# A change to a kernel

A Trainium2 kernel in raw Bass. Each change is traced through the code before it is run; then its result is given, and at the end why.

## The inputs

From the reference program:

~~~python
D_MODEL = 1024
BATCH = 1
SEQ = 256
DEPTH = 1
CHUNK = 64
Q_BLOCK = 128
RMS_EPS = 1e-6
ROPE_THETA = 10000.0
MAX_STREAM_OFFSET_CHUNKS = 512
DA_HEADS = 8
DA_HEAD_DIM = 64
DA_QK_WIDTH = DA_HEADS * 2 * DA_HEAD_DIM
DA_V_DIM = 2 * DA_HEAD_DIM
DA_V_WIDTH = DA_HEADS * DA_V_DIM
MLA_HEADS = 8
MLA_Q_RANK = 384
MLA_KV_RANK = 256
MLA_NOPE_DIM = 128
MLA_ROPE_DIM = 64
MLA_V_DIM = 128
MLA_QK_DIM = MLA_NOPE_DIM + MLA_ROPE_DIM
MLA_V_WIDTH = MLA_HEADS * MLA_V_DIM
IN_SPLITS = (DA_QK_WIDTH, DA_QK_WIDTH, DA_V_WIDTH, MLA_Q_RANK, MLA_KV_RANK, MLA_ROPE_DIM,
             D_MODEL, D_MODEL)
IN_COLS = sum(IN_SPLITS)
D_FF = ((8 * D_MODEL // 3 + 255) // 256) * 256
RET_HEADS = 8
RET_QK_DIM = 64
RET_V_DIM = 128
DSA_HEADS = 8
DSA_HEAD_DIM = 64
DSA_KV_LATENT = 128
IDX_HEADS = 8
IDX_DIM = 64
IDX_TOPK = 256
N_BUCKETS = 32
MAX_DISTANCE = 128
N_GROUPS = 4
EXPERTS_PER_GROUP = 4
N_EXPERTS = N_GROUPS * EXPERTS_PER_GROUP
EXPERT_FF = 256
EXPERT_TOPK = 2
MOE_BLOCK = 4096
def setup_inputs(seed=0):
    out = dict(first_inputs(seed))
    for name, value in second_inputs(seed + 1).items():
        if name != "x":
            out[name + "_2"] = value
    return out
def setup_inputs(seed=0):
    import zlib
    import numpy as np
    out = dict(_drawn_inputs(seed))
    spreads = {}
    factors = {'q_a_norm': 6.802,
     'kv_a_norm': 4.676,
     'b_ada_2': 8.0,
     'norm_mix_g_2': 5.597,
     'ret_gn_g_2': 8.0,
     'dsa_kv_norm_g_2': 8.0,
     'rel_bias_2': 6.849,
     'b_gate_2': 8.0,
     'norm_ffn_g_2': 5.275,
     'b_group_router_2': 8.0,
     'b_expert_router_2': 8.0}
    for name, (base, spread) in spreads.items():
        noise = np.random.default_rng([zlib.crc32(name.encode()), seed]).standard_normal(out[name].shape)
        drawn = base * np.exp(spread * noise) if base else spread * noise
        out[name] = __import__('jax').numpy.asarray(drawn.astype(out[name].dtype))
    for name, factor in factors.items():
        out[name] = (out[name] * factor).astype(out[name].dtype)
    return out
~~~

## The kernel

This version passes the check below. Parts that the changes do not touch are left out, as marked.

~~~python
from contextlib import ExitStack
import numpy as np
import concourse.bass as bass
from concourse import mybir
F32 = mybir.dt.float32
F32R = mybir.dt.float32r
I32 = mybir.dt.int32
ALU = mybir.AluOpType
ACT = mybir.ActivationFunctionType
AX = mybir.AxisListType
P = 128
D = 1024
S = 256
NT = S // P
# ... lines 15 to 17 left out
W = 512
# ... lines 19 to 24 left out
EPS = 1e-6
# ... lines 26 to 28 left out
QR, KVR, ROPE, NOPE = 384, 256, 64, 128
MLA_QK = NOPE + ROPE
# ... lines 31 to 33 left out
EW = 256
N_FFN = DFF // EW
N_EXP = 16
# ... lines 37 to 45 left out
TWO_PI_PARTS = (6.28125, 0.0019350051879882812, 3.01991598819e-07)
ROUND = 12582912.0
SM_DA, SM_CQ, SM_CKV, SM_LT, SM_B, SM_END = 0, 128, 512, 768, 896, 916
JOBS = [("x1", D, EPS, 2, 2), ("cq", QR, EPS, 2, 2), ("ckv", KVR, EPS, 2, 2)]
JOBS += [(f"da{n}", 2 * DA_HD, EPS, 2, 2) for n in range(HEADS)]
JOBS += [("wo.0", D, EPS, 2, 1), ("wo.1", D, EPS, 2, 1), ("x2", D, EPS, 2, 2)]
# ... lines 52 to 58 stand in the diff
IDX_FILL = [1] * 5 + [0] * 3
RET_FILL = [1] * 9
DSA_FILL = [2, 1, 0, 1, 0, 2, 1, 1, 1, 1]
ROTATED_AT = (3, 5)
KEY_ROTATED_AT = (2, 4)
# ... lines 64 to 70 left out
def shape_constants():
    c = np.zeros((P, C_END + X_END), np.float32)
    c[:, C_ID:C_ID + P] = np.eye(P, dtype=np.float32)
    k = np.arange(P)[:, None]
    q = np.arange(S)[None, :]
    d0 = np.abs(q - k).astype(np.float32)
    d0[(k // CHUNK) > (q // CHUNK)] = 1e30
    c[:, C_DIST:C_DIST + S] = d0
    d1 = np.abs(q[:, :P] - k).astype(np.float32)
    d1[(k // CHUNK) > (q[:, :P] // CHUNK)] = 1e30
    c[:, C_DIST + S:C_DIST + SC_W] = d1
    half = np.arange(32, dtype=np.float32)
    f2 = np.power(np.float32(10000.0), -(half * np.float32(2.0)) / np.float32(64)).astype(np.float32)
    for t in range(NT):
        ang = (np.arange(P, dtype=np.float32) + np.float32(t * P))[:, None] * f2[None, :]
        c[:, C_COS2 + 32 * t:C_COS2 + 32 * t + 32] = np.cos(ang.astype(np.float64))
        c[:, C_SIN2 + 32 * t:C_SIN2 + 32 * t + 32] = np.sin(ang.astype(np.float64))
    inv = np.float32(1.0) / np.power(np.float32(10000.0), half * np.float32(2.0 / 64)).astype(np.float32)
    c[:, C_FREQ:C_FREQ + 32] = inv
    c[:, C_W4:C_W4 + 4] = np.arange(4, 0, -1)
    c[:, C_W16:C_W16 + 16] = np.arange(16, 0, -1)
    x = c[:, C_END:]
    x[:, X_BEFORE:X_BEFORE + P] = np.triu(np.ones((P, P), np.float32), 1)
    x[:, X_COUNT:X_COUNT + P] = np.arange(P)
    x[:, X_COEF:X_COEF + 30] = np.array([row for _, row in CHOICES], np.float32).ravel()
    x[:, X_BASE:X_BASE + 10] = [base for base, _ in CHOICES]
    rel = np.arange(REL_W) - (S - 1)
    nb = BUCKETS // 2
    n = np.abs(rel)
# ... lines 100 to 195 left out
AHEAD = 6
# ... lines 197 to 200 left out
def down_unit(p):
    return U_MOE + 4 if p == 0 else N_UNITS - 2 if p == N_EXP - 1 else gate_up_unit(p + 1) + 4
# ... lines 203 to 232 left out
class Counted:
    def __init__(self, engine, done):
        self.engine, self.done, self.n = engine, done, 0
    def __call__(self, instruction):
        self.mark(instruction)
        self.wait()
# ... lines 239 to 241 left out
    def wait(self):
        self.engine.wait_ge(self.done, self.n)
def two_blocks(nc, ins, consts, one_hot_d, small_d, lambda_d, router_d, rel_rows, out):
    ctx = ExitStack()
    with ctx:
        homes = {}
        def sb(name, shape, dt=F32):
# ... lines 249 to 267 left out
        mod = sb("mod", [P, 6 * D])
        rows = sb("rows", [P, 4, D])
# ... lines 270 to 283 left out
        act_junk = idk_t[:, :].bitcast(mybir.dt.bfloat16)
# ... lines 285 to 303 left out
        xn, _ = carve(0, NT, D)
# ... lines 305 to 341 left out
        y_first = [mod[:, 4 * D:5 * D], rows[:, 0, :]]
# ... lines 343 to 367 left out
        y_bank = [[lin[:, 2, :], lin[:, 3, :]], [sco[:, 0, :], sco[:, 1, :]]]
# ... lines 369 to 374 left out
        def st(name, a=0, n=None):
            at, size = cols[name]
            return stat[:, at + a:at + (size if n is None else a + n)]
# ... lines 378 to 390 left out
        def ss(name, a):
            return stat[:, jobs[name][1] + a:jobs[name][1] + a + 1]
        def rstd(name, t):
            if name not in jobs:
                name, t = f"{name}.{t}", 0
            at = jobs[name][1] + jobs[name][4] + t
            return stat[:, at:at + 1]
# ... lines 398 to 400 left out
        used = sem("units_used")
# ... lines 402 to 407 left out
        rows_in = [sem(f"rows{r}_landed") for r in range(3)]
# ... lines 409 to 430 left out
        sq_act = sem("squares_by_act")
# ... lines 432 to 440 left out
        x_ready = sem("residual_updated")
        xn_ready = sem("normalised_rows_ready")
# ... lines 443 to 472 left out
        gates_known = sem("gates_known")
        y_first_done = sem("first_expert_sums_ready")
        y_first_out = sem("first_expert_sums_gated")
# ... lines 476 to 488 left out
        y_done = sem("expert_sums_ready")
# ... lines 490 to 492 left out
        stored = sem("output_stored")
# ... lines 494 to 521 left out
        def _(sp):
            def free_slot(u, shift=0, looped=False):
                if u >= NSLOT or looped:
                    sp.wait_ge(lo_ready, u - NSLOT + 1 + shift)
            def load(name, col=None, shift=0, first=None, looped=False, parts=None):
                weight, c0, width, nk = LOADS[name]
                u = BLOCKS[name][1] if first is None else first
                src = k_tiles(weight)
                for part in range(-(-nk // UK)):
# ... lines 531 to 545 left out
                    sp.dma_start(dst, src[:, part * UK:part * UK + n, where]).then_inc(landed[u % NSLOT], 16)
                    u += 1
            def load_slice(u, e, down, shift=0):
                if not down:
                    for half in range(2):
                        for w in ("w_ffn_gate", "w_ffn_up"):
                            free_slot(u, shift)
                            src = k_tiles(w)[:, 4 * half:4 * half + 4, bass.ds(e * EW, EW)]
# ... lines 554 to 556 left out
                else:
                    for k in range(2):
                        free_slot(u, shift)
                        src = ins["w_ffn_down"][0, bass.ds(e * EW + k * P, P), :]
                        sp.dma_start(raw[:, u % NSLOT, :], src).then_inc(landed[u % NSLOT], 16)
# ... lines 562 to 577 left out
            def free_raw(u):
# ... lines 579 to 581 left out
                if before < U_MOE:
                    sp.wait_ge(lo_ready, before + 1)
                else:
                    sp.wait_ge(used, before + 1)
            def load_gate_up(p, e):
                u = gate_up_unit(p)
                for half in range(2):
                    for w in ("w_exp_gate_2", "w_exp_up_2"):
                        free_raw(u)
                        src = ins[w][0, bass.ds(e, 1)].rearrange("e (k p) n -> p (e k) n", p=P)
                        sp.dma_start(raw_tiles(u)[:, 0, :].rearrange("p (k n) -> p k n", k=4),
                                     src[:, 4 * half:4 * half + 4, :]).then_inc(landed[RAW_AT[u][0]], 16)
                        u += 1
            def load_down(p, e):
                u = down_unit(p)
                for k in range(2):
                    free_raw(u)
                    src = ins["w_exp_down_2"][0, bass.ds(e, 1)].rearrange("e f n -> (e f) n")
                    sp.dma_start(raw_tiles(u)[:, 0, :], src[k * P:(k + 1) * P, :]).then_inc(landed[RAW_AT[u][0]], 16)
                    u += 1
            def load_experts():
                load_gate_up(0, 0)
                sp.wait_ge(evac["dve"], BLOCKS["gt3"][4])
                load_down(0, 0)
                sp.wait_ge(scored, 3 * HEADS)
                sp.wait_ge(used, BLOCKS["xo1"][1])
                sp.wait_ge(xn_ready, 3 * NT)
                sp.wait_ge(bases_ready, 1)
# ... lines 610 to 623 left out
            sp.dma_start(cst[:, 0:P], consts[:, 0:P]).then_inc(ident_in, 16)
            sp.dma_start(x[:, 0, :], ins["x"][0, 0:P, :]).then_inc(x_in[0], 16)
# ... lines 626 to 628 left out
            sp.dma_start(x[:, 1, :], ins["x"][0, P:S, :]).then_inc(x_in[1], 16)
            load("in0", parts=(2, 3))
            load("in1")
            with sp.Fori(1, 2) as i:
                for j in range(2):
                    load("in0", i * (2 * W) + j * W, i * 8, BLOCKS["in0"][1] + 4 * j, True)
            def load_early(n):
                if n == 0:
                    sp.wait_ge(rows_used, 1)
                if n == 1:
                    sp.wait_ge(roped_qk, 1)
                if n >= 3:
                    sp.wait_ge(ada_done, n - 2)
                c = slice(n // DK * D, (n // DK + 1) * D)
                sp.dma_start(early_slots[n % 3], ins["w_ada_2"][0, n % DK * P:(n % DK + 1) * P, c])\
# ... lines 644 to 650 left out
            sp.dma_start(rows[:, 1, :], row_source("ln_mix_post")).then_inc(rows_in[1], 16)
            load("wo0")
            sp.wait_ge(ada_done, 2 * DK)
            sp.dma_start(rows[:, 2, :], row_source("ln_ffn_pre")).then_inc(rows_in[2], 16)
            sp.dma_start(rows[:, 3, :], row_source("ln_ffn_post")).then_inc(rows_in[2], 16)
            load("wo1")
            load_mlp("FFN", N_FFN)
            with sp.Fori(0, 3) as i:
# ... lines 659 to 662 left out
            sp.wait_ge(rows_used, 4)
            gate_src = bass.AP(ins["b_gate_2"].tensor, 0, [[0, P], [1, 2 * D]])
            sp.dma_start(rows[:, 2:4, :].rearrange("p a n -> p (a n)"), gate_src).then_inc(rows_in[2], 16)
            for n in range(4):
                load(f"gt{n}")
            sp.wait_ge(rows_used, 5)
            sp.dma_start(rows[:, 0, :], row_source("norm_ffn_g_2")).then_inc(rows_in[0], 16)
            sp.dma_start(rows[:, 1, :], row_source("norm_final_g_2")).then_inc(rows_in[1], 16)
            for name in ("ro0", "ro1", "do0", "do1", "xo0", "xo1"):
                load(name)
# ... lines 673 to 681 stand in the diff
            n = groups * 64
            by_cos = temp[:, 0, 0:n].rearrange("p (g a n) -> p g a n", g=groups, a=2)
            by_sin = temp[:, 1, 0:n].rearrange("p (g a n) -> p g a n", g=groups, a=2)
            step.mark(engine.tensor_tensor(by_cos, v, over(cos, groups, 2), ALU.mult))
            step.mark(engine.tensor_tensor(by_sin[:, :, 0, :], v[:, :, 1, :], over(nsin, groups), ALU.mult))
            step(engine.tensor_tensor(by_sin[:, :, 1, :], v[:, :, 0, :], over(sin, groups), ALU.mult))
            step(engine.tensor_tensor(v if out is None else out, by_cos, by_sin, ALU.add))
        @block.gpsimd
        def _(pool):
            step = Counted(pool, pool_step)
            step(pool.memset(st("neg_half"), -0.5))
            pool.memset(ones[:, :], 1.0).then_inc(mod_clear, 1)
            def clear_rows(n, c):
                pool.memset(mod[:, c], 0.0).then_inc(mod_clear, 1)
                pool.wait_ge(mod_clear, n)
                pool.dma_start(mod[0:1, c], ins["b_ada_2"][:, c]).then_inc(bias_in, 16)
# ... lines 698 to 715 left out
            def norm_job(name):
# ... lines 717 to 721 left out
                else:
                    pool.wait_ge(sq_act, n_act)
# ... lines 724 to 758 left out
            def ada_early(n):
# ... lines 760 to 767 left out
                pool.tensor_tensor(acc, acc, early_slots[n % 3], ALU.add).then_inc(ada_done, 1)
# ... lines 769 to 778 left out
            pool.dma_start(rows[:, 0, :], row_source("norm_mix_g_2")).then_inc(pool_rows_in[0], 16)
            pool.dma_start(rows[:, 1, :], row_source("ret_gn_g_2")).then_inc(pool_rows_in[1], 16)
# ... lines 781 to 786 left out
            pool.wait_ge(x_ready, 2 * NT)
# ... lines 788 to 808 left out
            for h in range(HEADS):
# ... lines 810 to 813 left out
                pool.tensor_tensor(b[:, P:SC_W], rel_b[h], sel_mask[:, P:SC_W], ALU.add).then_inc(bm_ready, 1)
# ... lines 815 to 819 left out
        def _(act):
            split_at = [0]
            unit_at = [0]
            sq_at = [0]
            def split(u, shift=0, looped=False):
                if u >= U_MOE:
# ... lines 826 to 830 left out
                    if n == 2:
                        act.wait_ge(used, HI_AT[u + 1][1] + 1)
                    act.activation(hi_tiles(u, n), raw_tiles(u, n), ACT.Copy).then_inc(hi_ready, n)
# ... lines 834 to 836 left out
                if u >= NSLOT or looped:
                    act.wait_ge(used, u - NSLOT + 1 + shift)
                act.activation(w_hi[:, s, :], raw[:, s, :], ACT.Copy).then_inc(hi_ready, 1)
            def split_to(n):
                while split_at[0] < min(n, N_UNITS):
                    split(split_at[0])
                    split_at[0] += 1
# ... lines 844 to 854 left out
            def evacuate(name):
                number, u0, units, _, _ = BLOCKS[name]
                act.wait_ge(used, u0 + units)
# ... lines 858 to 872 left out
                for t in range(NT):
                    if kind == "in" and n >= 8:
                        c = (n - 8) * W
                        i = act.activation(gate1[:, t, c:c + W], lin[:, bank + t, :], ACT.Tanh,
                                           scale=st("half_r", t, 1))
                    elif kind == "in" and n < 6:
                        i = act.activation(qkv[:, t, n * W:(n + 1) * W], lin[:, bank + t, :], ACT.Copy,
                                           scale=rstd("x1", t))
# ... lines 881 to 891 left out
            def gate_tanh(name):
# ... lines 893 to 895 left out
                act.activation(g, g, ACT.Tanh, scale=0.5).then_inc(tanh_ready, 1)
            def block_loop(first, pairs, target, scale=lambda t: 1.0, start=None):
                number, u0, units, _, _ = BLOCKS[first]
                assert u0 + LEAD <= split_at[0] <= u0 + 4 and unit_at[0] == u0
                def pair(i, looped):
                    for j in range(2):
# ... lines 902 to 907 left out
                        act.wait_ge(used, i * 8 + (u0 + 4 * j + 4))
                        act.nop()
                        bank = 2 * ((number + j) % 2)
                        for t in range(NT):
                            e = act.activation(target[:, t, bass.ds(i * (2 * W) + j * W, W)],
                                               lin[:, bank + t, :], ACT.Copy, scale=scale(t))
# ... lines 914 to 921 left out
            def turned_hi(name, hi, k0, nk):
                act.wait_ge(turned, TURNS[name][0] + 1)
                src = bank_of(name)[:, 0:nk * S].rearrange("p (k n) -> p k n", k=nk)
                act.activation(hi[:, k0:k0 + nk, :], src, ACT.Copy).then_inc(turn_hi, 1)
            def rows_hi(label, t, scale=1.0):
                for g in (2 * t, 2 * t + 1):
                    act.wait_ge(turned, TURNS[f"{label}.{g}"][0] + 1)
                    act.activation(a_hi[:, 4 * (g % 2):4 * (g % 2) + 4, t * P:(t + 1) * P],
                                   bank_of(f"{label}.{g}").rearrange("p (k n) -> p k n", k=4), ACT.Copy, scale=scale)\
                        .then_inc(turn_hi, 1)
            def turned_copy(name, targets):
                act.wait_ge(turned, TURNS[name][0] + 1)
# ... lines 934 to 948 stand in the diff
                    act.wait_ge(mixed, n - 1)
                for j in range(comps):
                    for t in range(NT):
                        c = slice(0, P) if t == 0 else slice(P, SC_W)
                        k = 4 * (n % 2) + 2 * t + j
                        dst = probs[:, n % 2, j, c]
                        if comps == 2:
                            src = sco[:, j, c]
                        elif n < 2 * HEADS:
                            src = sco[:, n % 2, c]
                        else:
                            src = dst
                        i = act.activation(dst, src, ACT.Exp, bias=st("nmax", k, 1), accum_out=st("rsum", k, 1))
# ... lines 962 to 966 left out
            def gained_hi(g):
                act.wait_ge(turned, TURNS[f"x1.{g}"][0] + 1)
                for k in range(4):
                    kt = 4 * (g % 2) + k
                    i = act.activation(a_hi[:, kt, g // 2 * P:(g // 2 + 1) * P], bank_of(f"x1.{g}")[:, k * P:(k + 1) * P],
                                       ACT.Copy, scale=gain_col[:, kt:kt + 1])
                i.then_inc(turn_hi, 1)
            act.wait_ge(pool_step, 1)
            act.activation(st("route", 30, 1), st("neg_half", 0, 1), ACT.Copy)
# ... lines 976 to 982 left out
            squares("x1", [x[:, t, :] for t in range(NT)])
            gained_hi(2)
            gained_hi(3)
            def start_step(k):
                if k == 3:
                    act.wait_ge(consts_in, 96)
                    act.activation(c_col[:, :], probs[:, 0, 0, 0:DK], ACT.Silu).then_inc(silu_c, 1)
                    act.activation(router_hi[:, :, :], router[:, :, :], ACT.Copy).then_inc(route_hi, 1)
# ... lines 991 to 994 left out
                if k == 4:
                    act.wait_ge(lam_in, 1)
                    act.activation(st("lam", 2, 2), st("lam", 0, 2), ACT.Exp).then_inc(lam_exp, 1)
# ... lines 998 to 1015 left out
            def shift_copied(n0, n1):
                for n in range(n0, n1):
                    act.wait_ge(shift_summed, n + 1)
                    act.activation(mod[:, n * W:(n + 1) * W], sco[:, n % 2, :], ACT.Copy).then_inc(shift_out, 1)
# ... lines 1020 to 1044 left out
            scale = MLA_QK ** -0.5
# ... lines 1046 to 1081 left out
            act.wait_ge(used, u_next)
# ... lines 1083 to 1088 left out
            act.wait_ge(x_ready, NT)
            squares("x2", [x[:, t, :] for t in range(NT)])
            def silu_step(scale, u_end, shift=0):
                act.wait_ge(used, u_end + shift)
                for t in range(NT):
                    act.activation(act_s[:, t, :], lin[:, t, 0:EW], ACT.Silu, scale=scale(t)).then_inc(silud, 1)
# ... lines 1095 to 1131 left out
            act.wait_ge(used, u_next)
            squares("ffn.1", [sco[:, 0:2, :]])
            act.wait_ge(x_ready, NT + 1)
# ... lines 1135 to 1138 left out
            for n in range(2):
                act.wait_ge(early_summed, n + 1)
                act.activation(mod[:, (6 + n) * W:(7 + n) * W], lin[:, n, :], ACT.Copy).then_inc(early_out, 1)
            act.wait_ge(x_ready, NT + 2)
# ... lines 1143 to 1222 left out
            act.wait_ge(used, BLOCKS["xo1"][1])
            split_to(u_next + 2)
            act.wait_ge(x_ready, 2 * NT + 1)
# ... lines 1226 to 1228 left out
            act.wait_ge(x_ready, 2 * NT + 2)
# ... lines 1230 to 1233 left out
            act.wait_ge(xn_ready, 3 * NT)
            for t in range(NT):
                act.activation(xn_hi[:, t, :], xn[:, t, :], ACT.Copy).then_inc(rows_hi_ready, 1)
            def first_silu(t):
                if t == 0:
                    act.wait_ge(first_rows, 6)
                else:
                    act.wait_ge(used, gate_up_unit(0) + 4)
                act.activation(act_s[:, t, :], lin[:, t, 0:EW], ACT.Silu).then_inc(silud, 1)
            def first_turn_hi(t):
                act.wait_ge(turned, TURNS[("moe0", "moe0b")[t]][0] + 1)
                c = slice(t * P, (t + 1) * P)
                act.activation(b_hi[:, 0:2, c], turn[:, 0, :].rearrange("p (k n) -> p k n", k=2)[:, :, c], ACT.Copy)\
                   .then_inc(turn_hi, 1)
            def expert_silu(p):
                act.wait_ge(used, gate_up_unit(p) + 4)
                for t in range(NT if dense(p) else 1):
                    act.activation(act_s[:, t, :], lin[:, t, 0:EW], ACT.Silu).then_inc(silud, 1)
            def expert_hi(p):
                act.wait_ge(turned, TURNS[f"moe{p}"][0] + 1)
                n = S if dense(p) else P
                act.activation(b_hi[:, 0:2, 0:n], turn[:, 0, 0:2 * n].rearrange("p (k n) -> p k n", k=2), ACT.Copy)\
                   .then_inc(turn_hi, 1)
            def side(p, step):
                for name in SIDE.get((p, step), ()):
                    act.wait_ge(side_filled, SIDE_ORDER.index(name) + 1)
                    if name.startswith("gather"):
                        act.activation(xc_hi[:, int(name[6:]), :], turn[:, 1, 0:SP_W], ACT.Copy).then_inc(side_hi, 1)
                    elif name.startswith("spread"):
                        c = slice(int(name[6:]) * P, (int(name[6:]) + 1) * P)
                        act.activation(spread[:, :, c], turn[:, 1, 0:SP_W].rearrange("p (q n) -> p q n", q=n_small),
                                       ACT.Copy).then_inc(side_free, 1)
                    else:
                        act.activation(slot_gate[:, 0:N_EXP - DENSE], turn[:, 1, 0:N_EXP - DENSE], ACT.Copy)\
                           .then_inc(side_free, 1)
            def slot_sums_hi(p):
                if follows_group(p + 1):
                    act.wait_ge(slots_done, sum(follows_group(a) for a in range(p + 2)))
                else:
                    act.wait_ge(used, down_unit(p) + 2)
                for n in range(2):
                    act.activation(y_hi[:, n * W:(n + 1) * W], y_slots[n], ACT.Copy).then_inc(slots_hi, 1)
# ... lines 1276 to 1278 left out
            act.activation(mix[0:20, 0:S], sco[0:20, 0, 0:S], ACT.Copy).then_inc(routed_out, 1)
            first_turn_hi(0)
            first_silu(1)
            first_turn_hi(1)
            act.wait_ge(route_in, 1)
            act.activation(route_x, route_x, ACT.Exp).then_inc(route_e, 1)
            split_to(u + 1)
            act.wait_ge(route_in, 2)
            act.activation(route_y, route_y, ACT.Exp).then_inc(route_e, 1)
# ... lines 1288 to 1308 stand in the diff
            side(0, "gate_up")
            split_to(u + AHEAD + 4)
            for p in range(1, N_EXP):
                u = gate_up_unit(p + 1) + AHEAD
                expert_hi(p)
                for kt in (1, 3, 5):
# ... lines 1315 to 1317 left out
                        slot_sums_hi(p)
                split_to(u + 4)
                if p + 1 < N_EXP:
                    expert_silu(p + 1)
                side(p, "gate_up")
                split_to(u + 6)
# ... lines 1324 to 1332 stand in the diff
            unit_at = [0]
            step = Counted(dve, dve_step)
            def split(u, shift=0):
                if u >= U_MOE:
                    n = 1 if u < U_PAIRS else 2
# ... lines 1338 to 1347 left out
            def split_to(n):
                while split_at[0] < min(n, N_UNITS):
                    split(split_at[0])
                    split_at[0] += 1
# ... lines 1352 to 1359 left out
            def evacuate(name):
                number, u0, units, _, _ = BLOCKS[name]
                dve.wait_ge(used, u0 + units)
# ... lines 1363 to 1367 left out
                if kind == "gt":
                    dve.wait_ge(rows_in[2], 48)
                    bias = rows[:, 2 + n // 2, (n % 2) * W:(n % 2) * W + W]
                    for t in range(NT):
                        i = dve.tensor_tensor(gate2[:, t, c], lin[:, bank + t, :], bias, ALU.add)
# ... lines 1373 to 1391 left out
            def merge_rows(name, gate, t):
# ... lines 1393 to 1396 left out
                dve.tensor_tensor(gate[:, t, c], gate[:, t, c], gate[:, t, cb], ALU.add).then_inc(merged, 1)
            def merge_last(name, gate, label, next_block, count):
# ... lines 1399 to 1404 left out
                dve.wait_ge(used, u_next)
# ... lines 1406 to 1421 left out
            def ada_part(g0, i, k):
# ... lines 1423 to 1427 left out
                dve.scalar_tensor_tensor(out=acc, in0=ada_slots[k % n_s], scalar=c_col[:, k:k + 1], in1=acc,
                                         op0=ALU.mult, op1=ALU.add).then_inc(ada_done, 1)
# ... lines 1430 to 1447 left out
            def turned_lo(name, hi, lo, k0, nk):
                turn_pairs[0] += 1
                dve.wait_ge(turn_hi, turn_pairs[0])
                src = bank_of(name)[:, 0:nk * S].rearrange("p (k n) -> p k n", k=nk)
                up = hi[:, k0:k0 + nk, :].bitcast(F32)
                dve.tensor_tensor(lo[:, k0:k0 + nk, :], src, up, ALU.subtract).then_inc(freed["dve"], 1)
            def rows_lo(label, t, scale=None):
                for g in (2 * t, 2 * t + 1):
# ... lines 1456 to 1458 left out
                    src = bank_of(f"{label}.{g}").rearrange("p (k n) -> p k n", k=4)
# ... lines 1460 to 1498 left out
            def row_sums(n):
                dve.wait_ge(expd, n + 1)
                k = 4 * (n % 2)
                dve.reciprocal(st("rinv", k, 4)[:, 0:4:2], st("rsum", k, 4)[:, 0:4:2]).then_inc(mixed, 1)
            def gained(t, gain):
                return dve.tensor_tensor(xn[:, t, :], x[:, t, :], gain, ALU.mult)
            def modulated(name, t, shift):
                wait_norm(f"{name}.{t}")
                dve.scalar_tensor_tensor(out=xn[:, t, :], in0=xn[:, t, :], scalar=rstd(name, t), in1=shift,
                                         op0=ALU.mult, op1=ALU.add).then_inc(xn_ready, 1)
            def weighted(t, banks, gain, name=None):
                for n in range(2):
                    if name is not None:
                        dve.wait_ge(sq_act, jobs[f"{name}.{t}"][5] + min(0, n + 1 - jobs[f"{name}.{t}"][4]))
                    step.mark(dve.tensor_tensor(xn[:, t, n * W:(n + 1) * W], banks[n], gain[:, n * W:(n + 1) * W],
                                                ALU.mult))
            def add_normed(name, t):
                wait_norm(f"{name}.{t}")
                step.wait()
                dve.scalar_tensor_tensor(out=x[:, t, :], in0=xn[:, t, :], scalar=rstd(name, t), in1=x[:, t, :],
                                         op0=ALU.mult, op1=ALU.add).then_inc(x_ready, 1)
# ... lines 1520 to 1547 left out
            step.wait()
            step.mark(dve.tensor_scalar(kmul[:, 0:64], half, 1.0 / (2 * np.pi), 0.25, ALU.mult, ALU.add))
            step.mark(dve.tensor_scalar(kmul[:, 64:128], two, 1.0 / (2 * np.pi), None, ALU.mult))
            step.wait()
# ... lines 1552 to 1603 left out
            for i in range(HEADS + 2):
# ... lines 1605 to 1624 left out
                if i < HEADS:
# ... lines 1626 to 1636 left out
                    step.wait()
# ... lines 1638 to 1678 left out
            def wo_rows(t):
                add_normed("wo", t)
                dve.wait_ge(x_ready, t + 1)
                gained(t, rows[:, 2, :]).then_inc(xn_ready, 1)
# ... lines 1683 to 1687 left out
            dve.wait_ge(used, u_next)
# ... lines 1689 to 1693 left out
            dve.wait_ge(xn_ready, NT)
# ... lines 1695 to 1754 left out
            dve.wait_ge(x_ready, NT + 1)
            step(gained(0, mod[:, D:2 * D]))
            dve.wait_ge(used, u_next)
# ... lines 1758 to 1761 left out
            dve.wait_ge(x_ready, 2 * NT)
# ... lines 1763 to 1788 left out
            for i in range(HEADS):
# ... lines 1790 to 1798 left out
                step.wait()
# ... lines 1800 to 1806 left out
            step.wait()
# ... lines 1808 to 1829 left out
            for i in range(HEADS + 3):
# ... lines 1831 to 1843 left out
                if 1 <= i <= HEADS:
# ... lines 1845 to 1851 left out
                    step.wait()
# ... lines 1853 to 1856 left out
            step.wait()
            dve.nop().then_inc(ret_done, 1)
            for i in range(HEADS + 2):
# ... lines 1860 to 1862 left out
                if i < HEADS:
# ... lines 1864 to 1868 left out
                    dve.scalar_tensor_tensor(out=probs[:, h, 0, :], in0=sco[:, h, 0:SC_W], scalar=64 ** -0.5,
                                             in1=probs[:, h, 1, :], op0=ALU.mult, op1=ALU.add).then_inc(copied, 1)
# ... lines 1871 to 1900 left out
            def gain_v(t):
                dve.wait_ge(x_ready, 2 * NT + t + 1)
# ... lines 1903 to 1909 left out
            dve.wait_ge(used, u_next)
# ... lines 1911 to 1949 left out
            step.wait()
# ... lines 1951 to 1963 left out
            step.wait()
# ... lines 1965 to 1978 left out
            step.wait()
# ... lines 1980 to 2009 left out
            step.wait()
# ... lines 2011 to 2015 left out
            step.wait()
            step(dve.tensor_tensor(st("gates"), r_oh, r_em, ALU.add))
            dve.nop().then_inc(gates_known, 1)
            def expert_hidden(p):
                tokens = NT if dense(p) else 1
                silus[0] += tokens
                dve.wait_ge(silud, silus[0])
                for t in range(tokens):
                    if dense(p):
                        gate = gates_p[:, N_EXP * t + WORK[p]:N_EXP * t + WORK[p] + 1]
                    else:
                        gate = slot_gate[:, WORK[p] - DENSE:WORK[p] - DENSE + 1]
                    i = dve.scalar_tensor_tensor(out=hid[:, t, :], in0=act_s[:, t, :], scalar=gate,
                                                 in1=lin[:, t, EW:2 * EW], op0=ALU.mult, op1=ALU.mult)
                i.then_inc(hid_ready, 1)
# ... lines 2031 to 2047 left out
            gate_in = per(st("gates"), N_EXP)
            gate_out = per(gates_p, N_EXP)
            def by_choice_of(first, terms):
                n = terms[0][2]
                out = gate_out[:, :, first:first + n]
                for a, (at, scalar, _) in enumerate(terms):
                    if a == 0:
                        step(dve.tensor_scalar(out, gate_in[:, :, at:at + n], scalar, None, ALU.mult))
                    else:
                        i = dve.scalar_tensor_tensor(out=out, in0=gate_in[:, :, at:at + n], scalar=scalar, in1=out,
                                                     op0=ALU.mult, op1=ALU.add)
# ... lines 2059 to 2065 left out
            by_choice_of(12, [(12, pick(9), 4), (8, pick(6), 4)])
            dve.nop().then_inc(gates_ready, 1)
            def slot_sums_lo(p):
                q = small_group(p)
                for n in range(2):
                    dve.wait_ge(slots_hi, 2 * q + n + 1)
# ... lines 2072 to 2081 stand in the diff
                u = gate_up_unit(p + 1) + AHEAD
                expert_lo(p)
                for kt in (1, 3, 5):
                    split_to(u + 1 + kt // 2)
                    side(p, kt)
                    if kt == 3 and closes_group(p) and follows_group(p + 1):
                        slot_sums_lo(p)
                if p in (1, 2):
                    t = p - 1
                    dve.wait_ge(y_first_out, 2 * NT)
                    dve.wait_ge(freed["act"], TURNS["ad11"][2])
                    step(dve.tensor_tensor(y_first[t], y_first[t], mod[:, 5 * D:6 * D], ALU.mult))
                    step(dve.tensor_tensor(x[:, t, :], x[:, t, :], y_first[t], ALU.add))
                split_to(u + 4)
                if p + 1 < N_EXP:
                    expert_hidden(p + 1)
                side(p, "gate_up")
                split_to(u + 6)
                side(p, "down")
                if closes_group(p) and not follows_group(p + 1):
# ... lines 2102 to 2117 stand in the diff
            unit_at = [0]
            def three(dst, l_hi, l_lo, r_hi, r_lo, start, stop):
                pe.matmul(dst, l_hi, r_hi, start=start, stop=False)
                pe.matmul(dst, l_hi, r_lo, start=False, stop=False)
                return pe.matmul(dst, l_lo, r_hi, start=False, stop=stop)
# ... lines 2123 to 2135 left out
            def column_unit(name, part):
# ... lines 2137 to 2146 left out
                i.then_inc(used, 1)
            def product_unit(name, part, shift=0, first=None, tokens=(0, 1)):
# ... lines 2149 to 2180 left out
                if 1 in tokens:
                    i.then_inc(used, 1)
# ... lines 2183 to 2194 left out
            def unit_rest(name, part, t):
# ... lines 2196 to 2202 left out
                if t == 1:
                    i.then_inc(used, 1)
# ... lines 2205 to 2336 left out
            pe.transpose(sco[:, 0, 0:DK], rows[0:DK, 0, 0:P], ident[0:DK, 0:DK]).then_inc(gain_turned, 1)
# ... lines 2338 to 2438 left out
            def mlp(name, label, n, rows_label, count):
                u = BLOCKS[name][1]
                turn0, _, freed0 = TURNS[f"{label}0"]
                def gate_up(u, shift=0):
                    for half in range(2):
# ... lines 2444 to 2452 left out
                        i.then_inc(used, 2)
                def first_gate_up(u):
                    for t in range(NT):
                        dst = lin[:, t, :].rearrange("p (a n) -> p a n", a=2)
                        c = slice(t * P, (t + 1) * P)
                        for half in range(2):
# ... lines 2459 to 2475 left out
                            if t == 1:
                                i.then_inc(used, 2)
                def last_down(e, u):
# ... lines 2479 to 2487 left out
                    for t in range(NT):
                        c = slice(t * P, (t + 1) * P)
                        for k in range(2):
# ... lines 2491 to 2498 left out
                            if t == 1:
                                i.then_inc(used, 1)
# ... lines 2501 to 2509 left out
                def down(e, u, first=False, shift=0, shift_e=0):
                    pe.wait_ge(freed["dve"], freed0 + e + shift_e)
                    for k in range(2):
# ... lines 2513 to 2520 left out
                        i.then_inc(used, 1)
# ... lines 2522 to 2681 left out
            def first_gate_up():
                u = gate_up_unit(0)
                for t in range(NT):
# ... lines 2685 to 2688 left out
                    for half in range(2):
# ... lines 2690 to 2708 left out
                        if t == 1:
                            i.then_inc(used, 2)
                    if t == 0:
                        i.then_inc(first_rows, 1)
            def first_down():
# ... lines 2714 to 2716 left out
                for t in range(NT):
                    pe.wait_ge(freed["dve"], TURNS[("moe0", "moe0b")[t]][2])
                    c = slice(t * P, (t + 1) * P)
                    for k in range(2):
# ... lines 2721 to 2726 left out
                        if t == 1:
                            i.then_inc(used, 1)
                    if t == 0:
                        i.then_inc(y_first_done, 1)
# ... lines 2731 to 2760 left out
            def expert_gate_up(p):
                u = gate_up_unit(p)
                q = small_group(p)
                for half in range(2):
# ... lines 2765 to 2768 left out
                    for k in range(4):
# ... lines 2770 to 2780 left out
                        if kt == 3 or kt == 7:
                            i.then_inc(used, 2)
                        side(p - 1, kt)
                side(p - 1, "gate_up")
            def gate_up_after_group(p):
                u = gate_up_unit(p)
                for t in range(NT):
# ... lines 2788 to 2790 left out
                    for half in range(2):
# ... lines 2792 to 2797 left out
                        if t == 1:
                            i.then_inc(used, 2 + 2 * half)
# ... lines 2800 to 2807 left out
            def expert_down(p):
                u = down_unit(p)
                q = small_group(p)
                pe.wait_ge(freed["dve"], TURNS[f"moe{p}"][2])
                if p == 1:
                    pe.wait_ge(y_first_out, 2 * NT)
                for k in range(2):
                    pe.wait_ge(lo_ready, u + k + 1)
                    wh, wl = hi_tiles(u + k)[:, 0, :], lo_tiles(u + k)[:, 0, :]
                    for n in range(2):
                        wc = slice(n * W, (n + 1) * W)
                        if q is None:
                            for t in range(NT):
                                c = slice(t * P, (t + 1) * P)
                                i = three(y_bank[t][n], b_hi[:, k, c], b_lo[:, k, c], wh[:, wc], wl[:, wc],
# ... lines 2823 to 2826 left out
                    if not follows_group(p + 1):
                        i.then_inc(used, 1)
                    elif k == 1:
                        i.then_inc(slots_done, 1)
            def last_down(p):
                u = down_unit(p)
                pe.wait_ge(turn_hi, HI_MADE[f"moe{p}"])
                pe.wait_ge(hi_ready, u + 2)
                for k in range(2):
                    for n in range(2):
                        pe.matmul(y_bank[0][n], b_hi[:, k, 0:P], hi_tiles(u + k)[:, 0, n * W:(n + 1) * W], start=False,
                                  stop=False)
                pe.wait_ge(freed["dve"], TURNS[f"moe{p}"][2])
# ... lines 2840 to 2854 stand in the diff
                    for t in range(NT):
                        to = spread[:, q, t * P:(t + 1) * P]
                        pe.matmul(y_bank[t][n], to, y_hi[:, n * W:(n + 1) * W], start=False, stop=False)
                        pe.matmul(y_bank[t][n], to, y_lo[:, n * W:(n + 1) * W], start=False, stop=False)
            banks_free("xo0")
# ... lines 2860 to 2863 left out
            for p in range(1, N_EXP - 1):
# ... lines 2865 to 2879 left out
            expert_turn(N_EXP - 1)
            last_down(N_EXP - 1)
# ... lines 2882 to 2886 left out
def kernel(**inputs):
# ... lines 2888 to 2890 left out
    a = {name: np.ascontiguousarray(value) for name, value in inputs.items()}
# ... lines 2892 to 2912 left out
~~~

## The check

Each version is built for the chip and then run in the instruction-level simulator with its race detector on. The run must end, and the outputs must be finite and agree with the reference within bounds. A version can fail by a data race, a semaphore race, a deadlock, NaN or inf, wrong values, a read of memory that it has not written, or a refusal by the build. The simulator fills memory that was never written with NaN and refuses most reads of bytes that still belong to an earlier tile.

## Change 1, to the kernel above

~~~diff
--- before.py
+++ after.py
@@ -52,7 +52,7 @@
 JOBS += [("ffn.0", D, EPS, 1, 1), ("ffn.1", D, EPS, 1, 1), ("u.0", D, EPS, 1, 1), ("u.1", D, EPS, 1, 1)]
 JOBS += [("lt", P, EPS, 2, 2)]
 JOBS += [(f"ret{n}", 1, GN_EPS, 4, 2) for n in range(HEADS)]
-JOBS += [("v.0", D, EPS, 1, 1), ("v.1", D, EPS, 1, 1), ("fin.0", D, EPS, 1, 1), ("fin.1", D, EPS, 1, 1)]
+JOBS += [("v.0", D, EPS, 1, 1), ("v.1", D, EPS, 1, 1), ("fin.0", D, EPS, 1, 1), ("fin.1", D, EPS, 2, 1)]
 JOB_NAMES = [j[0] for j in JOBS]
 DA_FILL = [(1, 1, 1)] * 6 + [(0, 1, 1)] * 3 + [(0, 1, 0)]
 MLA_FILL = [0] + [1] * 9
@@ -673,9 +673,11 @@
             load_experts()
             out_d = out[0].rearrange("(t p) n -> p t n", p=P)
             for t in range(NT):
-                sp.wait_ge(xn_ready, 3 * NT + t + 1)
-                sp.dma_start(out_d[:, t, :], xn[:, t, :]).then_inc(stored, 16)
-            sp.wait_ge(stored, 16 * NT)
+                for n in range(1 + t):
+                    c = slice(n * W, (n + 1) * W) if t else slice(0, D)
+                    sp.wait_ge(xn_ready, 3 * NT + t + n + 1)
+                    sp.dma_start(out_d[:, t, c], xn[:, t, c]).then_inc(stored, 16)
+            sp.wait_ge(stored, 16 * (NT + 1))
         def rotate(engine, step, temp, v, cos, sin, nsin, groups, out=None):
             def over(table, *dims):
                 return bass.AP(table.tensor, table.offset, [table.ap[0]] + [[0, n] for n in dims] + [[1, 32]])
@@ -934,15 +936,17 @@
                 for dst, src, scale in targets:
                     i = act.activation(dst, src, ACT.Copy, scale=scale)
                 i.then_inc(freed["act"], 1)
+            def square(name, a, src):
+                if sq_at[0]:
+                    act.wait_ge(sq_act, sq_at[0])
+                sq_at[0] += 1
+                junk = act_junk[:, 0:int(np.prod(src.shape[1:]))]
+                if len(src.shape) == 3:
+                    junk = junk.rearrange("p (a n) -> p a n", a=src.shape[1])
+                act.activation(junk, src, ACT.Square, accum_out=ss(name, a)).then_inc(sq_act, 1)
             def squares(name, sources):
                 for a, src in enumerate(sources):
-                    if sq_at[0]:
-                        act.wait_ge(sq_act, sq_at[0])
-                    sq_at[0] += 1
-                    junk = act_junk[:, 0:int(np.prod(src.shape[1:]))]
-                    if len(src.shape) == 3:
-                        junk = junk.rearrange("p (a n) -> p a n", a=src.shape[1])
-                    act.activation(junk, src, ACT.Square, accum_out=ss(name, a)).then_inc(sq_act, 1)
+                    square(name, a, src)
             def exps(n, comps):
                 act.wait_ge(masked, n + 1)
                 if n >= 2:
@@ -1288,21 +1292,15 @@
             split_to(u + 2)
             side(0, "down")
             split_to(u + 4)
-            def y_first_gated(t):
-                if t == 0:
-                    act.wait_ge(gates_known, 1)
-                    act.wait_ge(y_first_done, 1)
-                else:
-                    act.wait_ge(used, down_unit(0) + 2)
-                for n in range(2):
-                    act.activation(y_first[t][:, n * W:(n + 1) * W], y_bank[t][n], ACT.Copy,
-                                   scale=st("gates", N_EXP * t, 1)).then_inc(y_first_out, 1)
             side(0, 1)
-            y_first_gated(0)
+            act.wait_ge(gates_known, 1)
+            act.wait_ge(y_first_done, 1)
+            for n in range(2):
+                act.activation(y_first[0][:, n * W:(n + 1) * W], y_bank[0][n], ACT.Copy,
+                               scale=st("gates", 0, 1)).then_inc(y_first_out, 1)
             side(0, 3)
-            y_first_gated(1)
+            split_to(u + AHEAD)
             act.activation(st("route", 30, 1), st("neg_half", 0, 1), ACT.Silu)
-            split_to(u + AHEAD)
             side(0, 5)
             split_to(u + AHEAD + 2)
             expert_silu(1)
@@ -1324,9 +1322,11 @@
                 side(p, "down")
                 if closes_group(p) and not follows_group(p + 1):
                     slot_sums_hi(p)
-            for t in range(NT):
-                act.wait_ge(x_ready, 3 * NT + t + 1)
-                squares(f"fin.{t}", [x[:, t, :]])
+            act.wait_ge(x_ready, 3 * NT + 1)
+            squares("fin.0", [x[:, 0, :]])
+            for n in range(2):
+                act.wait_ge(x_ready, 3 * NT + 2 + n)
+                square("fin.1", n, x[:, 1, n * W:(n + 1) * W])
         @block.vector
         def _(dve):
             split_at = [0]
@@ -2072,10 +2072,14 @@
                     dve.tensor_tensor(y_lo[:, n * W:(n + 1) * W], y_slots[n],
                                       y_hi[:, n * W:(n + 1) * W].bitcast(F32), ALU.subtract).then_inc(slots_lo, 1)
             side(0, 3)
+            dve.wait_ge(used, down_unit(0) + 2)
+            for n in range(2):
+                dve.tensor_scalar(y_first[1][:, n * W:(n + 1) * W], y_bank[1][n], st("gates", N_EXP, 1), None,
+                                  ALU.mult).then_inc(y_first_out, 1)
             split_to(u + AHEAD)
             side(0, 5)
+            expert_hidden(1)
             split_to(u + AHEAD + 2)
-            expert_hidden(1)
             side(0, "gate_up")
             split_to(u + AHEAD + 4)
             for p in range(1, N_EXP):
@@ -2102,16 +2106,22 @@
                     slot_sums_lo(p)
             dve.wait_ge(freed["act"], TURNS["ad11"][2])
             for t in range(NT):
-                dve.wait_ge(y_done, t + 1)
-                weighted(t, y_bank[t], mod[:, 5 * D:6 * D])
-                step.wait()
-                dve.tensor_tensor(x[:, t, :], x[:, t, :], xn[:, t, :], ALU.add).then_inc(x_ready, 1)
-            dve.wait_ge(x_ready, 4 * NT)
+                for n in range(2):
+                    c, cm = slice(n * W, (n + 1) * W), slice(5 * D + n * W, 5 * D + (n + 1) * W)
+                    dve.wait_ge(y_done, 2 * t + n + 1)
+                    step(dve.tensor_tensor(xn[:, t, c], y_bank[t][n], mod[:, cm], ALU.mult))
+                    if t == 1:
+                        dve.tensor_tensor(x[:, t, c], x[:, t, c], xn[:, t, c], ALU.add).then_inc(x_ready, 1)
+                if t == 0:
+                    dve.tensor_tensor(x[:, t, :], x[:, t, :], xn[:, t, :], ALU.add).then_inc(x_ready, 1)
+            dve.wait_ge(x_ready, 4 * NT + 1)
             dve.wait_ge(rows_in[1], 32)
             for t in range(NT):
                 wait_norm(f"fin.{t}")
-                dve.scalar_tensor_tensor(out=xn[:, t, :], in0=x[:, t, :], scalar=rstd("fin", t), in1=rows[:, 1, :],
-                                         op0=ALU.mult, op1=ALU.mult).then_inc(xn_ready, 1)
+                for n in range(1 + t):
+                    c = slice(n * W, (n + 1) * W) if t else slice(0, D)
+                    dve.scalar_tensor_tensor(out=xn[:, t, c], in0=x[:, t, c], scalar=rstd("fin", t), in1=rows[:, 1, c],
+                                             op0=ALU.mult, op1=ALU.mult).then_inc(xn_ready, 1)
         @block.tensor
         def _(pe):
             turn_at = [0]
@@ -2840,15 +2850,15 @@
                 pe.wait_ge(lo_ready, u + 2)
                 for t in range(NT):
                     c = slice(t * P, (t + 1) * P)
-                    for k in range(2):
-                        for n in range(2):
+                    for n in range(2):
+                        for k in range(2):
                             wh, wl = (v(u + k)[:, 0, n * W:(n + 1) * W] for v in (hi_tiles, lo_tiles))
                             if t == 0:
                                 pe.matmul(y_bank[t][n], b_hi[:, k, c], wl, start=False, stop=False)
                                 i = pe.matmul(y_bank[t][n], b_lo[:, k, c], wh, start=False, stop=k == 1)
                             else:
                                 i = three(y_bank[t][n], b_hi[:, k, c], b_lo[:, k, c], wh, wl, False, k == 1)
-                    i.then_inc(y_done, 1)
+                        i.then_inc(y_done, 1)
             def spread_sums(q):
                 for n in range(2):
                     pe.wait_ge(slots_lo, 2 * q + n + 1)
~~~

### Trace

1. The diff, hunk by hunk.
- JOBS: `fin.1` goes from (1, 1) to (2, 1), so it has two square-sum columns in `stat`.
- SP: the row-tile 1 store becomes two 512-column stores. `xn_ready` waits become `3 * NT + t + n + 1` and the last `stored` wait becomes `16 * (NT + 1)`.
- ACT helpers: the body of `squares` becomes `square(name, a, src)`.
- ACT, expert 0: only `y_first[0]` (in `mod`) is filled, from `y_bank[0]`. The t = 1 half and its `used` wait go, and `split_to(u + AHEAD)` moves ahead of the Silu warm-up.
- ACT end: `fin.0` waits 3NT+1, and `fin.1` is squared in halves.
- DVE, expert 0: fills `y_first[1]` (`rows[:, 0, :]`) from `sco` banks 0 and 1, incrementing `y_first_out`. `expert_hidden(1)` moves before `split_to(u + AHEAD + 2)`.
- DVE end: sums, residual and output go by halves, touching `y_done`, `x_ready` and `xn_ready`.
- PE `last_down`: the loops over k and n are exchanged, and `y_done` is incremented per (t, n).

2. JOBS. Does (2, 1) mean two partial sums and one rstd? `rstd` computes `at = jobs[name][1] + jobs[name][4] + t`, and `weighted` waits `jobs[..][5] + min(0, n + 1 - jobs[..][4])`. Field 4 is thus the number of square columns and field 5 the cumulative count. `wo.0` and `wo.1` already use `D, EPS, 2, 1`, with the full width D, so that form of job exists. `ss("fin.1", 1)` is the second column and `rstd("fin", 1)` the one after it. The allocation of `stat` and the body of `norm_job` are left out. The growth is one fp32 column.

3. ACT squares. `fin.0` adds one `sq_act` increment and `fin.1` adds two, matching the table's 1 + 2. Each `square` first waits for the previous one, so the shared `act_junk` has no unordered rewrite. For `x[:, 1, n * W:(n + 1) * W]` the shape is [P, 512], so `junk` is 512 wide and the 3-D branch is skipped. Two sums over 512 columns cover all 1024. Pool's `pool.wait_ge(sq_act, n_act)` takes the cumulative value.

4. PE `last_down`. Before the wait on `freed["dve"]`, the hi·hi products for token tile 0 go to `y_bank[0][n]` for both k. Then t = 0, n = 0 runs k = 0 and k = 1, each with b_hi·wl and b_lo·wh, and the k = 1 matmul carries `stop=True` and increments `y_done` to 1. n = 1 gives 2, and t = 1 gives 3 and 4. Every `start` is False, so no has_written bits are cleared and the sum has the same terms. Both weight units are needed already at n = 0; `pe.wait_ge(lo_ready, u + 2)` precedes the loops.

5. Do PE and DVE now meet in a bank? DVE reads `y_bank[0][0]` (`lin[:, 2, :]`) after `y_done` 1 while PE writes `lin[:, 3, :]`. It reads `sco[:, 0, :]` after `y_done` 3 while PE writes `sco[:, 1, :]`. Each slice is 512 fp32 = 2 KiB, one whole bank. The Trainium skill's PSUM page says a collision needs the same bank and quadrant, and its TensorE page says matmuls complete in program order. An increment on the last matmul of a half therefore covers that half, whose bank PE never touches again in `last_down`.

6. DVE end. The waits `2 * t + n + 1` are 1, 2, 3, 4, as produced. Each product runs through `step(...)`, which increments and waits before the addition reads `xn`; the Vector page warns that the pipeline flush does not secure such a read. At t = 0 both halves have been waited for when the full-width addition reads `xn[:, 0, :]`.
The base of `x_ready` is 6 (`2 * NT + 2` was the earlier last wait). Additions give 7 for tile 0, then 8 and 9 for the halves of tile 1. ACT waits 7, 8 and 9, each value describing exactly the part it reads. DVE waits `4 * NT + 1` = 9, so `xn` is not overwritten by the output before the additions have read it. ACT and DVE only read `x` from there on.

7. Output. `xn_ready` stands at 6. DVE gives 7 (tile 0), 8 and 9 (tile 1, n = 0 and 1). SP waits 3·2+0+0+1 = 7, then 8, then 9. The range `1 + t` is one and two trips on both sides, and the slices agree. Three DMAs give 48, and `16 * (NT + 1)` = 48. Only the full total is waited for, so interleaved DMA increments cannot satisfy it early.

8. `y_first_out` now has two incrementing engines. Can a wait be met by the wrong one? ACT gives 2 and DVE gives 2. The printed waits, in PE `expert_down(1)` and in DVE at p = 1 and 2, are all `2 * NT` = 4, which needs every increment. Those waits protect both banks from PE's next accumulation and cover DVE's own writes to `y_first[1]` and ACT's to `y_first[0]`.

9. DVE's new reads. `dve.wait_ge(used, down_unit(0) + 2)` is the wait ACT had for the same banks; `first_down` increments `used` on its t = 1 matmuls. The operation has one PSUM input, an SBUF fp32 output and a [P, 1] fp32 scalar, which is legal. `st("gates", N_EXP, 1)` was written by `step(dve.tensor_tensor(st("gates"), ...))`, completed before DVE goes on, so no `gates_known` wait is needed. `rows[:, 0, :]` held `norm_ffn_g_2`; its read is on DVE and comes before the normalised rows. Meanwhile ACT reads `lin` banks 2 and 3 and expert 1's gate/up uses `lin` 0 and 1, so neither shares a bank with `sco` 0 and 1.

10. Does the new DVE wait deadlock? It needs `first_down`, whose units end at U_MOE + 6, and `freed["dve"]` for moe0b. DVE's lines before `side(0, 3)` are partly left out. However, PE's printed `side(p - 1, kt)` for p = 1 belongs to the gate/up of expert 1 (unit numbering puts it after down 0). No increment by DVE later than this point is named as a need of `first_down`, and ACT no longer waits there at all.

11. `expert_hidden(1)` moved ahead of a split. It waits for `expert_silu(1)`, which follows ACT's `split_to(u + AHEAD + 2)` and waits `used` at `gate_up_unit(1) + 4`. Reading `down_unit(0)` = U_MOE + 4 with two units, gate/up 1 is U_MOE + 6 to U_MOE + 9. If u is `gate_up_unit(1)`, as the loop's form suggests, DVE has already reached u + 6 = U_MOE + 12, past the 10 needed. ACT's earlier splits can only depend on `used` up to that same 10, since expert 1's transpose needs the hidden rows in either order. `side(0, 5)` still precedes it on both engines and `side(0, "gate_up")` still follows it.

12. ACT lost its `used` wait before `split_to(u + AHEAD)`. Is a hi tile overwritten early? For pairs, `act.wait_ge(used, HI_AT[u + 1][1] + 1)` is printed. Reuse of `b_hi` and `act_s` is guarded separately by `turned` and by `expert_silu(1)`'s `used` wait. The Silu warm-up writes only `route` column 30 and keeps its place after the Exp work.

13. Weighing. These changed counters agree: `y_done` 4, `x_ready` 9, `xn_ready` 9, `stored` 48, `y_first_out` 4. The riskiest new access is DVE reading `sco` and writing `rows[:, 0, :]` for expert 0, closed by `dve.wait_ge(used, down_unit(0) + 2)` before it and by the `y_first_out` waits of 4 after it. What remains open is in left-out lines: the width of `stat` and any further `y_first_out` reader. The forecast is that the version passes.

Verdict before the run: it passes the check (chance of passing: 89 in 100).

### Result

The version passed the check. It also gave the right result on a Trainium2 chip.

## Why change 1 passed

A near version failed with a semaphore race:

~~~text
SemaphoreRace: SP (I-9355) waits for semaphore $217 output_stored >= 32, which can be met by SP (I-924) (incremented it to 16), SP (I-926) (incremented it to 32) and also by SP (I-926) (incremented it to 32), SP (I-928) (incremented it to 48): on hardware the wait may pass after either.
~~~

From that version to this one:

~~~diff
--- before.py
+++ after.py
@@ -678,5 +678,5 @@
                     sp.wait_ge(xn_ready, 3 * NT + t + n + 1)
                     sp.dma_start(out_d[:, t, c], xn[:, t, c]).then_inc(stored, 16)
-            sp.wait_ge(stored, 16 * NT)
+            sp.wait_ge(stored, 16 * (NT + 1))
         def rotate(engine, step, temp, v, cos, sin, nsin, groups, out=None):
             def over(table, *dims):
~~~

The easiest place to break was the final store. Row tile 1 now leaves in two DMAs, so with `for n in range(1 + t)` three DMAs increment `stored` by 16 each, 48 in all. The last wait, `sp.wait_ge(stored, 16 * (NT + 1))`, asks for 48, which only all three completions can give.

The near version kept `sp.wait_ge(stored, 16 * NT)`, that is 32, with three DMAs possibly in flight. The message shows it: `output_stored >= 32` can be met by I-924 and I-926, or by I-926 and I-928, so the wait does not say which stores have landed. The Trainium skill's DMA page supports this: completion is not in issue order, and increments of several DMAs on one semaphore can fill a count together. The rule that decides the near version is in the message; the count of three comes from the code.

The other counters agree as well: `y_done` is produced to 4 and waited at 1 to 4, `x_ready` runs 7, 8, 9 with the last DVE wait at `4 * NT + 1` = 9, and `xn_ready` runs 7, 8, 9 against SP's waits. Each half is one PSUM bank, so DVE reads one while PE fills another.

The trace in hindsight. The forecast was right. Step 7 decided it: three DMAs, 48 counted, 48 waited for, and "Only the full total is waited for". That is the very count the near version missed.

Steps 5, 6 and 8 close the bank and counter risks on printed lines.

Steps 2, 10 and 11 rested partly on left-out lines: the width of `stat` and `norm_job`, the side work, and the value of `u`. The pass settles these for the simulator, and the chip run gave the right result.

To carry over. When one DMA on a shared completion semaphore is split in two and nothing orders the completions of the DMAs on it, recount the final wait: it must equal 16 times the number of DMAs issued, since a smaller total can be met by different sets of completions.
